# A change to a kernel

A Trainium2 kernel in raw Bass. Each change is traced through the code before it is run; then its result is given, and at the end why.

## The inputs

From the reference program:

~~~python
D_MODEL = 1024
BATCH = 1
SEQ = 1024
DEPTH = 1
D_MIX = D_MODEL
D_POOL = D_MIX // 2
POOL_WINDOWS = (2, 4, 8, 16)
N_POOL_GROUPS = len(POOL_WINDOWS)
POOL_GROUP = D_POOL // N_POOL_GROUPS
HEAD_DIM = 64
D_ATTN = D_MIX - D_POOL
N_HEADS = D_ATTN // HEAD_DIM
N_KV_HEADS = 2
GQA_GROUP = N_HEADS // N_KV_HEADS
D_KV = N_KV_HEADS * HEAD_DIM
WINDOW = 128
BLOCK = 128
IN_WIDTHS = (D_POOL, D_POOL, D_ATTN, D_KV, D_KV, D_ATTN)
D_IN = sum(IN_WIDTHS)
EPS = 1e-6
NEG_INF = -1e30
CHUNK = 64
Q_BLOCK = 128
H_FOX = 8
H_CHK = 8
W_FOX = H_FOX * HEAD_DIM
W_CHK = H_CHK * HEAD_DIM
LEFT_CHUNKS = 8
MAX_REL = 128
N_REL = 2 * MAX_REL + 1
N_BRANCH = 2
D_FF = 4 * D_MODEL
NEG = -1e30
N_IN = 3 * W_FOX + H_FOX + 3 * W_CHK + N_BRANCH * D_MODEL
SPLITS = tuple(np.cumsum([W_FOX, W_FOX, W_FOX, H_FOX, W_CHK, W_CHK, W_CHK]).tolist())
_drawn_inputs = setup_inputs
def setup_inputs(seed=0):
    out = dict(first_inputs(seed))
    for name, value in second_inputs(seed + 1).items():
        if name != "x":
            out[name + "_2"] = value
    return out
def setup_inputs(seed=0):
    import zlib
    import numpy as np
    out = dict(_drawn_inputs(seed))
    spreads = {}
    factors = {'attn_sinks': 5.432,
     'norm1_2': 8.0,
     'rel_bias_2': 3.264,
     'norm2_2': 3.597,
     'final_norm_2': 2.673}
    for name, (base, spread) in spreads.items():
        noise = np.random.default_rng([zlib.crc32(name.encode()), seed]).standard_normal(out[name].shape)
        drawn = base * np.exp(spread * noise) if base else spread * noise
        out[name] = __import__('jax').numpy.asarray(drawn.astype(out[name].dtype))
    for name, factor in factors.items():
        out[name] = (out[name] * factor).astype(out[name].dtype)
    return out
~~~

## The kernel

This version passes the check below. Parts that the changes do not touch are left out, as marked.

~~~python
from contextlib import ExitStack
import concourse.bass as bass
from concourse import mybir
ALU = mybir.AluOpType
ACT = mybir.ActivationFunctionType
F32 = mybir.dt.float32
F32R = mybir.dt.float32r
BF16 = mybir.dt.bfloat16
P = 128
S = 1024
D = 1024
NB = S // P
KT = D // P
HALF = 512
HD = 64
NH = 8
EPS = 1e-6
BIG = 1e30
# ... lines 19 to 27 left out
G_FORGET = 34
G_HEADS2 = 35
# ... lines 30 to 36 stand in the diff
HI_ELSEWHERE = 17
C_POOL, C_PGATE, C_Q, C_K, C_V, C_AGATE = 0, 512, 1024, 1536, 1664, 1792
C_QA, C_KA, C_VA, C_F, C_QC, C_KC, C_VC, C_GA, C_GB = 0, 512, 1024, 1536, 1544, 2056, 2568, 3080, 4104
# ... lines 40 to 43 left out
PAIRS = 4
# ... lines 45 to 58 left out
VALUES_PAIR, MIX_PAIR = (0, 2, 0, 0), (0, 2, 2, 2)
# ... lines 60 to 65 left out
ROOT_BANK = {1: 5, 2: 7}
SINK = 2 * P
# ... lines 68 to 74 left out
    out, first = [], 0
# ... lines 76 to 86 left out
def score_at(nk):
    parts = score_parts(nk)
    return HALF - parts[0] if len(parts) == 2 else 0
# ... lines 90 to 95 stand in the diff
    def done(self, ins):
        ins.then_inc(self.sem, 1)
        self.n += 1
    def wait(self):
        self.eng.wait_ge(self.sem, self.at + self.n)
    def loop(self, times, per, body):
        start = self.at + self.n
        with self.eng.Fori(0, times) as i:
            self.at, self.n = start + i * per, 0
            body(i)
            assert self.n == per, (self.n, per)
        self.at, self.n = start + times * per, 0
def build(nc, x, w_in, pool_w, pool_scale, attn_sinks, w_out, norm_pre, norm_post, norm1_2, w_in_2,
# ... lines 109 to 113 left out
    x1_store = nc.dram_tensor("x1_store", (P, KT, S), F32, kind="Internal").ap()
    base = (nc.sbuf_base + 31) // 32 * 32
    KB = 1024
    used = {"top": base}
    def place(name, shape, dtype, offset):
        return nc.alloc_sbuf_tensor_at(name, shape, dtype, offset=offset)
# ... lines 120 to 127 left out
    w_base = used["top"]
    w_hi = keep("w_hi", [P, 2, 4, P], F32R)
    w_lo = keep("w_lo", [P, 2, 4, P], F32R)
    h_hi = keep("h_hi", [P, KT, S], F32R)
    h_lo = keep("h_lo", [P, KT, S], F32R)
    rstd = keep("rstd", [P, S], F32)
    ident = keep("ident", [P, P], F32)
    ones = keep("ones", [P, P], F32R)
    rms = keep("rms", [P, 4, NB], F32)
    mean_w = keep("mean_w", [P, 1], F32)
    ident_b = keep("ident_b", [P, P], BF16)
    causal_b = keep("causal_b", [P, P], BF16)
    gains = keep("gains", [P, 5, KT], F32)
# ... lines 141 to 154 left out
    X = place("X", [P, KT, S], F32, X0)
    O0 = X0 + 32 * KB
    O = place("O", [P, KT, S], F32, O0)
    T0 = O0 + 32 * KB
    def t_at(name, shape, dtype, kib):
        return place(name, shape, dtype, T0 + int(kib * KB))
    sq = t_at("sq", [P, 2, S], F32, 40)
    sumsq = t_at("sumsq", [P, S], F32, 48)
    diag = [t_at("diag_hi", [P, S], F32R, 40), t_at("diag_lo", [P, S], F32R, 44)]
# ... lines 164 to 197 left out
    RAW_SET, HI_SET, LO_SET = (raw, raw_b), (w_hi, w_hi_b), (w_lo, w_lo_b)
# ... lines 199 to 203 left out
    o_hi = place("o_hi", [P, KT, S], F32R, X0)
    o_lo = place("o_lo", [P, KT, S], F32R, O0)
# ... lines 206 to 215 stand in the diff
        return ap.bitcast(F32)
    with ExitStack() as ctx:
        ps = ctx.enter_context(nc.psum_tensor("ps", [P, 8, HALF], F32))
        def pair(n):
            return ps[:, 2 * n:2 * n + 2, :].rearrange("p b n -> p (b n)")
        def bank(n, cols=HALF):
            return ps[:, n, 0:cols]
        def sem(name):
            return ctx.enter_context(nc.semaphore(name))
# ... lines 225 to 231 left out
        weights_split = sem("weights_split")
        halves_done = sem("halves_done")
        pairs_free = sem("pairs_free")
# ... lines 235 to 238 left out
        operand_ready = sem("operand_ready")
        squared = sem("squared")
        summed = sem("summed")
        mean_done = sem("mean_done")
        root_made = sem("root_made")
        diag_made = sem("diag_made")
        spread_done = sem("spread_done")
        rstd_ready = sem("rstd_ready")
# ... lines 247 to 280 left out
        x1_loaded = [sem(f"x1_loaded{k}") for k in range(KT)]
# ... lines 282 to 286 left out
        rel_stored = sem("rel_stored")
        band_stored = sem("band_stored")
# ... lines 289 to 296 stand in the diff
        y_turned = sem("y_turned")
        y_made = [sem("y_made0"), sem("y_made1")]
        out_stored = [sem(f"out_stored{n}") for n in range(4)]
        block = ctx.enter_context(nc.Block())
        w_in_v = w_in.rearrange("(k p) n -> p k n", p=P)
        w_in2_v = w_in_2.rearrange("(k p) n -> p k n", p=P)
        w_out_v = w_out.rearrange("(k p) n -> p k n", p=P)
        w_out2_v = w_out_2.rearrange("(k p) n -> p k n", p=P)
# ... lines 305 to 311 stand in the diff
                if before is not None:
                    sp.wait_ge(weights_split, before - 1)
                    sp.sem_inc(slots_begun)
                sp.dma_start(raw[:, slot], src).then_inc(raw_loaded[slot], 16)
            def chunk(g, w, col, w_second=None, first=False):
                if not isinstance(col, int):
                    col = sp.snap(col)
                for half in range(2):
                    if w_second is None:
                        src = w[:, 4 * half:4 * half + 4, bass.ds(col, P)]
                    else:
                        src = (w, w_second)[half][:, :, bass.ds(col, P)]
                    load(None if first else 2 * g + half, half, src)
# ... lines 325 to 341 left out
            for c in range(OUT1_CHUNKS + FQK_CHUNKS):
# ... lines 343 to 346 left out
                for half in range(2):
# ... lines 348 to 350 left out
                    sp.dma_start(RAW_SET[c % 2][:, half],
                                 w[:, 4 * half:4 * half + 4, col:col + P]).then_inc(sem_, 16)
            chunk(G_HEADS2 + 2, w_in2_v, C_VC)
            for g0, cols, j0 in ((G_HEADS2, (C_QC, C_KC, C_VC), 1), (G_HEADS2 + 12, (C_QA, C_KA, C_VA), 0)):
                with sp.Fori(j0, PAIRS) as j:
                    for n in range(3):
                        chunk(g0 + 3 * j + n, w_in2_v, cols[n] + j * P)
            with sp.Fori(0, 8) as i:
# ... lines 359 to 371 stand in the diff
            for n in range(4):
                sp.wait_ge(out_stored[n], 16 * (NB // 4))
        @block.gpsimd
        def _(pool):
            made = Count(pool, pool_made)
# ... lines 377 to 400 left out
            def chunk(g, first=False, raw_before=0, hi_before=0, slot_used=None):
                for half in range(2):
                    pool.wait_ge(raw_loaded[half], 16 * (g + 1 - raw_before))
                    if slot_used is not None:
                        pool.wait_ge(halves_done, slot_used + half)
                    elif not first:
                        pool.wait_ge(halves_done, 2 * g + half - 1)
                    pool.tensor_tensor(w_hi[:, half].rearrange("p k n -> p (k n)"),
                                       raw[:, half].rearrange("p k n -> p (k n)"),
                                       f32(ones[:, 0:1]).broadcast_to([P, 4 * P]), ALU.mult).then_inc(hi_made, 1)
                    pool.wait_ge(hi_made, 2 * g + half + 1 - hi_before)
                    pool.tensor_tensor(w_lo[:, half], raw[:, half], f32(w_hi[:, half]),
                                       ALU.subtract).then_inc(weights_split, 1)
            def chunks(g0, g1, **before):
                with pool.Fori(g0, g1) as g:
                    chunk(g, **before)
# ... lines 417 to 423 left out
            for c in range(1, OUT1_CHUNKS + FQK_CHUNKS):
                g, extra = G_OUT1 + c, c - OUT1_CHUNKS
                for half in range(2):
# ... lines 427 to 431 left out
                    else:
# ... lines 433 to 438 left out
                        elif extra < 0:
                            pool.wait_ge(halves_done, 2 * g + half - 3)
                        pool.tensor_tensor(hi.rearrange("p k n -> p (k n)"), src.rearrange("p k n -> p (k n)"),
                                           f32(ones[:, 0:1]).broadcast_to([P, 4 * P]), ALU.mult).then_inc(hi_made, 1)
# ... lines 443 to 449 stand in the diff
                half, kk = k // 4, k % 4
                if order is None:
                    order, slot = 2 * g + half, half
                else:
                    slot = order % 2
                if k == 0:
                    pe.wait_ge(pairs_free, g + 3 - dist_)
# ... lines 457 to 472 left out
            def chunk(g, to, dist_=2, **operand):
                for k in range(KT):
                    k_step(g, k, to, dist_, **operand)
            def mean_square(n):
                tokens = range(NB)
                if n in (1, 2):
                    pe.wait_ge(y_summed, KT * n)
                    tokens = range(4 * (n - 1), 4 * n)
                elif n == 3:
# ... lines 482 to 489 stand in the diff
                for part in range(2):
                    pe.wait_ge(diag_made, 2 * n + part + 1)
                    if n in (1, 2):
# ... lines 493 to 500 stand in the diff
                half, kk = k // 4, k % 4
                c = slice(n * HALF, (n + 1) * HALF)
# ... lines 503 to 699 left out
            with pe.Fori(1, 8) as i:
                g = G_GATES2 + 3 * i
                chunk(g, 0, dist_=2)
                chunk(g + 1, 1, dist_=3)
                chunk(g + 2, 2, dist_=3, hi=o_hi, lo=o_lo, split=3)
# ... lines 705 to 726 stand in the diff
                                      X[:, k, i * P:(i + 1) * P], ident[:])
                if ks[-1] == KT - 1:
# ... lines 729 to 735 stand in the diff
            for i in range(3):
                turn_result(i, [KT - 1])
# ... lines 738 to 745 left out
        def _(act):
# ... lines 747 to 757 left out
                load(fbias[:], forget_bias_2.rearrange("a h -> h a"))
                load(rel_in[:], rel_tail)
# ... lines 760 to 780 stand in the diff
                act.activation(q[a, hh], tmp[a], ACT.Copy, scale=-(HD ** -0.5)).then_inc(staged_hi, 1)
            def round_k(g, k, part, src=tmp):
                act.wait_ge(pairs_free, g + 3)
                hh, moved = part
                a = slice(0, HD) if hh == 0 else slice(HD, P)
                dst = slice(0, HD) if hh == moved else slice(HD, P)
                act.activation(k[dst, hh], src[a], ACT.Copy).then_inc(staged_hi, 1)
# ... lines 788 to 1007 left out
            act.wait_ge(halves_done, 2 * (G_OUT2 - 1))
            for k in range(KT):
# ... lines 1010 to 1035 stand in the diff
            act.wait_ge(scale_ready, 1)
            for i in range(1, NB, 2):
                act.wait_ge(y_turned, i + 1)
                if i >= 4:
                    act.wait_ge(out_stored[i % 4], 16)
                act.activation(y_out[:, i % 4], pair(Y_PAIR[i % 4]), ACT.Copy,
                               scale=rms[:, 2, i:i + 1]).then_inc(y_made[1], 1)
        @block.vector
        def _(dve):
            mine = Count(dve, own)
            def operand_lo(s, k, src, gain, hi=h_hi, lo=h_lo):
                dve.wait_ge(operand_hi, KT * s + k + 1)
                if gain is None:
                    ins = dve.tensor_tensor(lo[:, k], src[:, k], f32(hi[:, k]), ALU.subtract)
                else:
                    ins = dve.scalar_tensor_tensor(out=lo[:, k], in0=src[:, k], scalar=gains[:, gain, k:k + 1],
                                                   in1=f32(hi[:, k]), op0=ALU.mult, op1=ALU.subtract)
# ... lines 1053 to 1065 stand in the diff
                ms, root, y, t = (rms[:, c, 0:cols] for c in range(4))
                if n in ROOT_BANK:
                    ms, z, t = (ps[:, ROOT_BANK[n], 8 * c:8 * c + cols] for c in range(3))
# ... lines 1069 to 1076 left out
                    for part, col in enumerate((z, t)):
                        dve.tensor_tensor(diag[part][:, (n - 1) * HALF:n * HALF].rearrange("p (b n) -> p b n", n=P),
                                          ident[:].rearrange("p (a n) -> p a n", a=1).broadcast_to([P, cols, P]),
# ... lines 1080 to 1086 stand in the diff
                else:
                    mine.done(ins)
# ... lines 1089 to 1092 left out
                if n == 5:
                    dve.tensor_tensor(y, y, t, ALU.mult).then_inc(scale_ready, 1)
                    return
# ... lines 1096 to 1102 stand in the diff
                    if part == 0:
                        step(dve.tensor_tensor(t, y, f32(y_hi[:, 0:cols]), ALU.subtract))
            def step(ins):
                mine.done(ins)
                mine.wait()
# ... lines 1108 to 1458 left out
            gates(KT - 1)
            for k in range(KT - 1):
# ... lines 1461 to 1497 stand in the diff
            for i in range(0, NB, 2):
                dve.wait_ge(y_turned, i + 1)
                if i >= 4:
                    dve.wait_ge(out_stored[i % 4], 16)
                dve.tensor_scalar(y_out[:, i % 4], pair(Y_PAIR[i % 4]), rms[:, 2, i:i + 1], None,
                                  ALU.mult).then_inc(y_made[0], 1)
# ... lines 1504 to 1522 left out
    done = run_bass_kernel_spmd(nc, [arrays], core_ids=[0])
    return done.results[0]["out"]
~~~

## The check

Each version is built for the chip and then run in the instruction-level simulator with its race detector on. The run must end, and the outputs must be finite and agree with the reference within bounds. A version can fail by a data race, a semaphore race, a deadlock, NaN or inf, wrong values, a read of memory that it has not written, or a refusal by the build. The simulator fills memory that was never written with NaN and refuses most reads of bytes that still belong to an earlier tile.

## Change 1, to the kernel above

~~~diff
--- before.py
+++ after.py
@@ -30,7 +30,11 @@
 G_GATES2 = 59
 G_OUT2 = 83
 G_MLP = 91
-G_END = 155
+PAIRS_UP = 16
+W_SLOTS = 4
+ROWS = (0, 4, 1, 5, 2, 6, 3, 7)
+BANK_A, BANK_C, BANK_D = (4, 5), 6, 7
+N1, N2 = slice(0, 512), slice(512, 1024)
 OUT1_CHUNKS = 16
 FQK_CHUNKS = 3
 RAW_ELSEWHERE = 9
@@ -90,6 +94,22 @@
 UNITS = {k: units_of(k)[0] for k in (SWA, FOX, CHK)}
 GROUPS = {k: units_of(k)[1] for k in (SWA, FOX, CHK)}
 GROUP0 = {SWA: 0, CHK: PAIRS * GROUPS[SWA], FOX: PAIRS * (GROUPS[SWA] + GROUPS[CHK])}
+def weight_order():
+    order = [("P1", 0), ("P5", 0), ("P6", 0)]
+    for i in range(PAIRS_UP):
+        last = i + 1 == PAIRS_UP
+        if i:
+            order += [(f"D{j}", i - 1) for j in range(4)]
+        order += [("P2", i), ("P7", i)]
+        if not last:
+            order += [("P1", i + 1)]
+        order += [("P4", i), ("P3", i)]
+        if not last:
+            order += [("P6", i + 1), ("P5", i + 1)]
+    return order + [(f"D{j}", PAIRS_UP - 1) for j in range(4)]
+W_ORDER = weight_order()
+W_AT = {op: n for n, op in enumerate(W_ORDER)}
+P_AT = {op: n for n, op in enumerate(op for op in W_ORDER if op[0][0] == "P")}
 class Count:
     def __init__(self, eng, sem):
         self.eng, self.sem, self.at, self.n = eng, sem, 0, 0
@@ -206,10 +226,36 @@
     g_z = t_at("g_z", [P, 2, S], F32, 4)
     merge = t_at("merge", [P, KT, S], F32, 12)
     g_m = t_at("g_m", [P, 2, S], F32, 44)
-    relu = t_at("relu", [P, 2, S], F32, 32)
-    hid = t_at("hid", [P, 2, S], F32, 40)
-    u_hi = t_at("u_hi", [P, KT, S], F32R, 0)
-    u_lo = place("u_lo", [P, KT, S], F32R, O0)
+    def z_at(name, shape, dtype, kib):
+        return place(name, shape, dtype, O0 + kib * KB)
+    def in_h(name, shape, dtype, kib):
+        return place(name, shape, dtype, H0 + kib * KB)
+    H0 = w_base + 8 * KB
+    HALF_K = [P, 4, HALF]
+    b11, t1, t2, b21, t3 = ((z_at(f"{n}_hi", HALF_K, F32R, 16 * i), z_at(f"{n}_lo", HALF_K, F32R, 16 * i + 8))
+                            for i, n in enumerate(("b11", "t1", "t2", "b21", "t3")))
+    b22, t4 = ((in_h(f"{n}_hi", HALF_K, F32R, 16 * i), in_h(f"{n}_lo", HALF_K, F32R, 16 * i + 8))
+               for i, n in enumerate(("b22", "t4")))
+    OPERAND = {"P1": b11, "P2": b21, "P3": b22, "P4": t4, "P5": t1, "P6": t2, "P7": t3}
+    BLOCK_K = [P, 4, 2 * P]
+    up_1 = [z_at("up_10", BLOCK_K, F32, 80), z_at("up_11", BLOCK_K, F32, 102)]
+    up_2 = [place("up_20", BLOCK_K, F32, base), z_at("up_21", BLOCK_K, F32, 88)]
+    W_SLOT = [P, 4, P]
+    slot_hi = [z_at("slot_hi0", W_SLOT, F32R, 84), place("slot_hi1", W_SLOT, F32R, w_base),
+               place("slot_hi2", W_SLOT, F32R, w_base + 2 * KB), in_h("slot_hi3", W_SLOT, F32R, 48)]
+    slot_lo = [z_at("slot_lo0", W_SLOT, F32R, 86), place("slot_lo1", W_SLOT, F32R, w_base + 4 * KB),
+               place("slot_lo2", W_SLOT, F32R, w_base + 6 * KB), in_h("slot_lo3", W_SLOT, F32R, 50)]
+    t1_f, t2_f, t3_f = (z_at(f"{n}_f", [P, HALF], F32, 88 + 2 * i) for i, n in enumerate(("t1", "t2", "t3")))
+    t4_f = [z_at("t4_f0", [P, HALF], F32, 92), in_h("t4_f1", [P, HALF], F32, 62)]
+    hid_hi_t = in_h("hid_hi_t", [P, 2, S], F32R, 32)
+    hid_lo_t = in_h("hid_lo_t", [P, 2, S], F32R, 40)
+    s1_t = [in_h("s1_0", [P, HALF], F32, 52), in_h("s1_1", [P, HALF], F32, 54)]
+    down_raw = [in_h("down_raw0", [P, 2, 2 * P], F32, 56), in_h("down_raw1", [P, 2, 2 * P], F32, 58)]
+    sum_up = in_h("sum_up", W_SLOT, F32, 60)
+    r_t = z_at("r_t", [P, 2, S], F32, 94)
+    sq_m = z_at("sq_m", [P, 2, S], F32, 94)
+    diag_m = [in_h("diag_m_hi", [P, S], F32R, 32), in_h("diag_m_lo", [P, S], F32R, 36)]
+    sumsq_m = z_at("sumsq_m", [P, S], F32, 102)
     y_out = t_at("y_out", [P, 4, D], F32, 0)
     x_in = place("x_in", [P, NB, D], F32, O0)
     def f32(ap):
@@ -289,8 +335,28 @@
         branch_hi = sem("branch_hi")
         branch_ready = sem("branch_ready")
         merged = sem("merged")
-        hid_hi = sem("hid_hi")
-        hidden_ready = sem("hidden_ready")
+        u_mid = sem("u_mid")
+        u_hi_made = sem("u_hi_made")
+        u_lo_made = sem("u_lo_made")
+        t4_mid = sem("t4_mid")
+        t4_hi_made = sem("t4_hi_made")
+        t4_ready = sem("t4_ready")
+        b22_hi_made = sem("b22_hi_made")
+        b22_ready = sem("b22_ready")
+        up_1_loaded = [sem("up_1_loaded0"), sem("up_1_loaded1")]
+        up_2_loaded = [sem("up_2_loaded0"), sem("up_2_loaded1")]
+        down_loaded = [sem("down_loaded0"), sem("down_loaded1")]
+        slot_hi_made = sem("slot_hi_made")
+        w_made = sem("w_made")
+        p_done = sem("p_done")
+        down_done = sem("down_done")
+        s1_made = sem("s1_made")
+        c_read = sem("c_read")
+        d_read = sem("d_read")
+        r_made = sem("r_made")
+        hid_hi_made = sem("hid_hi_made")
+        hid_ready = sem("hid_ready")
+        x_added = sem("x_added")
         x_gained = sem("x_gained")
         mean_read = sem("mean_read")
         scale_ready = sem("scale_ready")
@@ -305,7 +371,7 @@
         wa_v = w_branch_a_2.rearrange("(k p) n -> p k n", p=P)
         wb_v = w_branch_b_2.rearrange("(k p) n -> p k n", p=P)
         up_v = w_up_2.rearrange("(k p) n -> p k n", p=P)
-        down_v = w_down_2.rearrange("(c k p) n -> c p k n", k=KT, p=P)
+        down_v = w_down_2.rearrange("(k p) n -> p k n", p=P)
         @block.sync
         def _(sp):
             def load(before, slot, src):
@@ -359,13 +425,37 @@
                 chunk(G_GATES2 + 3 * i, w_in2_v, C_GA + i * P)
                 chunk(G_GATES2 + 3 * i + 1, w_in2_v, C_GB + i * P)
                 chunk(G_GATES2 + 3 * i + 2, wa_v, i * P, w_second=wb_v)
-            with sp.Fori(0, 8) as i:
-                chunk(G_OUT2 + i, w_out2_v, i * P)
-            for c in range(4):
-                with sp.Fori(0, 8) as i:
-                    chunk(G_MLP + 16 * c + i, up_v, c * D + i * P)
-                with sp.Fori(0, 8) as i:
-                    chunk(G_MLP + 16 * c + 8 + i, down_v[c], i * P)
+            with sp.Fori(0, 4) as i:
+                chunk(G_OUT2 + 2 * i, w_out2_v, i * P)
+                chunk(G_OUT2 + 2 * i + 1, w_out2_v, (i + 4) * P)
+            def load_up(i):
+                if i >= 2:
+                    sp.wait_ge(w_made, W_AT["P3", i - 2] + 1)
+                elif i == 0:
+                    sp.wait_ge(merged, KT)
+                else:
+                    sp.wait_ge(mean_done, 5)
+                    sp.wait_ge(u_lo_made, 20)
+                cols = slice(2 * P * i, 2 * P * (i + 1))
+                sp.dma_start(up_1[i % 2][:], up_v[:, 0:4, cols]).then_inc(up_1_loaded[i % 2], 16)
+                if i == 0:
+                    sp.wait_ge(weights_split, 2 * G_MLP)
+                sp.dma_start(up_2[i % 2][:], up_v[:, 4:8, cols]).then_inc(up_2_loaded[i % 2], 16)
+            def load_down(i):
+                for j in range(4):
+                    n = 4 * i + j
+                    if n >= 2:
+                        before_last = (f"D{(n - 2) % 4}", (n - 2) // 4)
+                        sp.wait_ge(w_made, W_AT[before_last] + 1)
+                    sp.dma_start(down_raw[n % 2][:], down_v[:, 2 * i:2 * i + 2, 2 * P * j:2 * P * (j + 1)]
+                                 ).then_inc(down_loaded[n % 2], 16)
+            load_up(0)
+            load_up(1)
+            for i in range(1, PAIRS_UP):
+                if i + 1 < PAIRS_UP:
+                    load_up(i + 1)
+                load_down(i - 1)
+            load_down(PAIRS_UP - 1)
             for i in range(NB):
                 sp.wait_ge(y_made[i % 2], i // 2 + 1)
                 sp.dma_start(out[0, i * P:(i + 1) * P, :], y_out[:, i % 4]).then_inc(out_stored[i % 4], 16)
@@ -443,7 +533,70 @@
                         pool.wait_ge(hi_made, 2 * (G_OUT1 + 1) + (half + 1 if c == 1 else c + 1))
                     pool.tensor_tensor(lo, src, f32(hi), ALU.subtract).then_inc(weights_split, 1)
             chunk(G_HEADS2 + 2, raw_before=RAW_ELSEWHERE, hi_before=HI_ELSEWHERE, slot_used=2 * (G_OUT1 + 14) + 1)
-            chunks(G_HEADS2 + 3, G_END, raw_before=RAW_ELSEWHERE, hi_before=HI_ELSEWHERE)
+            chunks(G_HEADS2 + 3, G_MLP, raw_before=RAW_ELSEWHERE, hi_before=HI_ELSEWHERE)
+            def split_to_slot(op, src):
+                n = W_AT[op]
+                slot = n % W_SLOTS
+                if n >= W_SLOTS:
+                    name, i = W_ORDER[n - W_SLOTS]
+                    if name[0] == "P":
+                        pool.wait_ge(p_done, P_AT[name, i] + 1)
+                    else:
+                        pool.wait_ge(down_done, 8 * i + 2 * int(name[1]) + 2)
+                elif slot:
+                    pool.wait_ge(halves_done, 2 * G_MLP - (1 if slot == 1 else 0))
+                if src.shape[1] == 2:
+                    hi = slot_hi[slot][:].rearrange("p (k a) n -> p k (a n)", k=2)
+                    lo = slot_lo[slot][:].rearrange("p (k a) n -> p k (a n)", k=2)
+                    one = f32(ones[:, 0:1]).rearrange("p (a b) -> p a b", a=1).broadcast_to([P, 2, 2 * P])
+                else:
+                    hi, lo = slot_hi[slot][:], slot_lo[slot][:]
+                    one = f32(ones[:, 0:1]).rearrange("p (a b) -> p a b", a=1).broadcast_to([P, 4, P])
+                pool.tensor_tensor(hi, src, one, ALU.mult).then_inc(slot_hi_made, 1)
+                pool.wait_ge(slot_hi_made, n + 1)
+                pool.tensor_tensor(lo, src, f32(hi), ALU.subtract).then_inc(w_made, 1)
+            def block(i, row, col):
+                t = (up_1, up_2)[col - 1][i % 2]
+                return t[:, :, (row - 1) * P:row * P]
+            def combine(dst, a, b, op):
+                made.done(pool.tensor_tensor(dst, a, b, op))
+                made.wait()
+            def sums(i):
+                pool.wait_ge(up_2_loaded[i % 2], 16 * (i // 2 + 1))
+                pool.wait_ge(w_made, W_AT["P1", i] + 1)
+                if i == 0:
+                    pool.wait_ge(halves_done, 2 * G_MLP)
+                combine(sum_up[:], block(i, 2, 1), block(i, 2, 2), ALU.add)
+                combine(block(i, 2, 1), block(i, 2, 1), block(i, 1, 1), ALU.subtract)
+                combine(block(i, 1, 1), sum_up[:], block(i, 1, 1), ALU.subtract)
+            pool.wait_ge(up_1_loaded[0], 16)
+            split_to_slot(("P1", 0), block(0, 1, 1))
+            sums(0)
+            split_to_slot(("P5", 0), sum_up[:])
+            split_to_slot(("P6", 0), block(0, 1, 1))
+            for i in range(PAIRS_UP):
+                for j in range(4 if i else 0):
+                    n = 4 * (i - 1) + j
+                    pool.wait_ge(down_loaded[n % 2], 16 * (n // 2 + 1))
+                    split_to_slot((f"D{j}", i - 1), down_raw[n % 2][:])
+                split_to_slot(("P2", i), block(i, 1, 2))
+                split_to_slot(("P7", i), block(i, 2, 1))
+                if i + 1 < PAIRS_UP:
+                    pool.wait_ge(up_1_loaded[(i + 1) % 2], 16 * ((i + 1) // 2 + 1))
+                    split_to_slot(("P1", i + 1), block(i + 1, 1, 1))
+                split_to_slot(("P4", i), block(i, 2, 2))
+                pool.wait_ge(w_made, W_AT["P2", i] + 1)
+                combine(block(i, 1, 2), block(i, 1, 2), block(i, 1, 1), ALU.subtract)
+                split_to_slot(("P3", i), block(i, 1, 2))
+                if i + 1 < PAIRS_UP:
+                    pool.wait_ge(w_made, W_AT["P5", i] + 1)
+                    sums(i + 1)
+                    split_to_slot(("P6", i + 1), block(i + 1, 1, 1))
+                    split_to_slot(("P5", i + 1), sum_up[:])
+            for j in range(4):
+                n = 4 * (PAIRS_UP - 1) + j
+                pool.wait_ge(down_loaded[n % 2], 16 * (n // 2 + 1))
+                split_to_slot((f"D{j}", PAIRS_UP - 1), down_raw[n % 2][:])
         @block.tensor
         def _(pe):
             def k_step(g, k, to, dist_, hi=h_hi, lo=h_lo, ready=None, split=None, order=None):
@@ -482,8 +635,9 @@
                     pe.wait_ge(x1_summed, 2 * KT)
                 else:
                     pe.wait_ge(summed, KT * (1 + max(n - 3, 0)))
+                sums, to = (sumsq, 6) if n < 4 else (sumsq_m, 0 if n == 4 else 6)
                 for i, b in enumerate(tokens):
-                    mm = pe.matmul(ps[:, 6, i:i + 1], sumsq[:, b * P:(b + 1) * P], mean_w[:],
+                    mm = pe.matmul(ps[:, to, i:i + 1], sums[:, b * P:(b + 1) * P], mean_w[:],
                                    start=True, stop=True)
                 mm.then_inc(mean_done, 1)
             def spread_rms(n):
@@ -493,8 +647,9 @@
                         mm = pe.matmul(bank(8 - n), ones[:], diag[part][:, (n - 1) * HALF:n * HALF],
                                        start=part == 0, stop=part == 1)
                         continue
+                    d, to = (diag, 6) if n < 4 else (diag_m, 2)
                     for b in range(2):
-                        mm = pe.matmul(bank(6 + b), ones[:], diag[part][:, b * HALF:(b + 1) * HALF],
+                        mm = pe.matmul(bank(to + b), ones[:], d[part][:, b * HALF:(b + 1) * HALF],
                                        start=part == 0, stop=part == 1)
                 mm.then_inc(spread_done, 1)
             def half_step(k, n, to, w1, w2):
@@ -705,22 +860,81 @@
             with pe.Fori(0, 4) as i:
                 chunk(G_OUT2 + 2 * i, 0, ready=(operand_ready, 3 * KT + 1))
                 chunk(G_OUT2 + 2 * i + 1, 1)
-            for c in range(4):
-                def up(i, b):
-                    chunk(G_MLP + 16 * c + 2 * i + b, b, hi=u_hi, lo=u_lo, ready=(operand_ready, 4 * KT + 1))
-                first = 0
-                if c == 0:
-                    up(0, 0)
-                    mean_square(4)
-                    up(0, 1)
+            def product(name, i, to, first=True):
+                n = W_AT[name, i]
+                hi, lo = slot_hi[n % W_SLOTS], slot_lo[n % W_SLOTS]
+                b_hi, b_lo = OPERAND[name]
+                pe.wait_ge(w_made, n + 1)
+                for k in range(4):
+                    if i == 0:
+                        if name == "P4":
+                            pe.wait_ge(t4_ready, k + 1)
+                        elif name == "P3":
+                            pe.wait_ge(b22_ready, k + 1)
+                        else:
+                            pe.wait_ge(u_lo_made, 5 * k + {"P1": 1, "P5": 2, "P2": 3, "P6": 4, "P7": 5}[name])
+                    o = bank(to)
+                    pe.matmul(o, hi[:, k], b_hi[:, k], start=first and k == 0, stop=False, skip_group_check=not first)
+                    pe.matmul(o, hi[:, k], b_lo[:, k], start=False, stop=False, skip_group_check=not first)
+                    mm = pe.matmul(o, lo[:, k], b_hi[:, k], start=False, stop=first and k == 3,
+                                   skip_group_check=not first)
+                mm.then_inc(p_done, 1)
+            def first_of_a(i):
+                if i >= 2:
+                    pe.wait_ge(r_made, 4 * (i - 2) + (1 if i > 2 else 4))
+                product("P1", i, BANK_A[i % 2])
+            def first_of_d(i):
+                if i:
+                    pe.wait_ge(d_read, 3 * i)
+                product("P6", i, BANK_D)
+            def first_of_c(i):
+                if i:
+                    pe.wait_ge(c_read, 2 * i)
+                product("P5", i, BANK_C)
+            def down(i):
+                pe.wait_ge(hid_ready, 4 * i + 4)
+                for q in range(8):
+                    n, m = W_AT[f"D{q // 2}", i], 8 * i + q
+                    hi = slot_hi[n % W_SLOTS][:].rearrange("p (k a) n -> p k a n", k=2)
+                    lo = slot_lo[n % W_SLOTS][:].rearrange("p (k a) n -> p k a n", k=2)
+                    if q % 2 == 0:
+                        pe.wait_ge(w_made, n + 1)
+                    if m >= 2:
+                        pe.wait_ge(x_added, m - 1)
+                    else:
+                        pe.wait_ge(rstd_ready, 3)
+                    for k in range(2):
+                        w1, w2 = hi[:, k, q % 2], lo[:, k, q % 2]
+                        for b in range(2):
+                            c = slice(b * HALF, (b + 1) * HALF)
+                            o = bank(2 * (q % 2) + b)
+                            pe.matmul(o, w1, hid_hi_t[:, k, c], start=k == 0, stop=False)
+                            pe.matmul(o, w1, hid_lo_t[:, k, c], start=False, stop=False)
+                            mm = pe.matmul(o, w2, hid_hi_t[:, k, c], start=False, stop=k == 1)
+                    mm.then_inc(down_done, 1)
+            first_of_a(0)
+            first_of_c(0)
+            mean_square(4)
+            first_of_d(0)
+            for i in range(PAIRS_UP):
+                if i:
+                    down(i - 1)
+                pe.wait_ge(s1_made, i + 1)
+                product("P2", i, BANK_A[i % 2], first=False)
+                pe.wait_ge(d_read, 3 * i + 1)
+                product("P7", i, BANK_D, first=False)
+                if i == 0:
                     spread_rms(4)
-                    first = 1
-                with pe.Fori(first, 4) as i:
-                    up(i, 0)
-                    up(i, 1)
-                with pe.Fori(0, 4) as i:
-                    chunk(G_MLP + 16 * c + 8 + 2 * i, 0, ready=(hidden_ready, KT * c + 1))
-                    chunk(G_MLP + 16 * c + 9 + 2 * i, 1)
+                if i + 1 < PAIRS_UP:
+                    first_of_a(i + 1)
+                pe.wait_ge(d_read, 3 * i + 2)
+                product("P4", i, BANK_D, first=False)
+                pe.wait_ge(c_read, 2 * i + 1)
+                product("P3", i, BANK_C, first=False)
+                if i + 1 < PAIRS_UP:
+                    first_of_d(i + 1)
+                    first_of_c(i + 1)
+            down(PAIRS_UP - 1)
             def turn_result(i, ks):
                 for k in ks:
                     mm = pe.transpose(ps[:, 2 * Y_PAIR[i % 4] + k // 4, (k % 4) * P:(k % 4 + 1) * P],
@@ -729,7 +943,7 @@
                     mm.then_inc(y_turned, 1)
             pe.wait_ge(x_gained, KT - 1)
             turn_result(0, range(KT - 1))
-            pe.wait_ge(pairs_free, G_END + 2)
+            pe.wait_ge(x_added, 8 * PAIRS_UP)
             for i in (1, 2):
                 turn_result(i, range(KT - 1))
             pe.wait_ge(x_gained, KT)
@@ -760,21 +974,24 @@
             def operand_hi_k(k, src, gain, hi=h_hi):
                 scale = 1.0 if gain is None else gains[:, gain, k:k + 1]
                 act.activation(hi[:, k], src[:, k], ACT.Copy, scale=scale).then_inc(operand_hi, 1)
-            def square(n, k, src):
+            def square(n, k, src, row=None):
+                row = k if row is None else row
                 if KT * n + k >= 2:
                     act.wait_ge(summed, KT * n + k - 1)
-                act.activation(sq[:, k % 2], src[:, k], ACT.Square).then_inc(squared, 1)
-            def inverse_rms(n, readers):
+                act.activation((sq_m if n else sq)[:, k % 2], src[:, row], ACT.Square).then_inc(squared, 1)
+            def inverse_rms(n, readers, between=None):
                 act.wait_ge(mean_done, n + 1)
                 cols = 4 if n in (1, 2) else NB
-                act.activation(rms[:, 1, 0:cols], bank(6, cols), ACT.Sqrt,
+                act.activation(rms[:, 1, 0:cols], bank(0 if n == 4 else 6, cols), ACT.Sqrt,
                                bias=eps_col[:, 0:1]).then_inc(root_made, 1)
                 if n in (1, 2, 5):
                     return
+                if between is not None:
+                    between()
                 act.wait_ge(spread_done, n + 1)
                 if readers is not None:
                     act.wait_ge(*readers)
-                act.activation(rstd[:], pair(3), ACT.Copy).then_inc(rstd_ready, 1)
+                act.activation(rstd[:], pair(1 if n == 4 else 3), ACT.Copy).then_inc(rstd_ready, 1)
             def round_q(g, q, hh):
                 act.wait_ge(pairs_free, g + 3)
                 a = slice(0, HD) if hh == 0 else slice(HD, P)
@@ -1010,26 +1227,63 @@
                 act.wait_ge(merged, k + 1)
                 operand_hi_k(k, merge, None)
             act.wait_ge(halves_done, 2 * G_OUT2)
+            for k in ROWS:
+                act.dma_start(X[:, k], x1_store[:, k]).then_inc(x1_loaded[k], 16)
+            for j, row in enumerate(ROWS):
+                kk, scale = row % 4, gains[:, 3, row:row + 1]
+                act.wait_ge(pairs_free, G_OUT2 + j + 3)
+                if row < 4:
+                    act.activation(b11[0][:, kk], X[:, row, N1], ACT.Copy, scale=scale).then_inc(u_hi_made, 1)
+                    act.wait_ge(u_mid, 3 * kk + 1)
+                    mine.done(act.activation(t1_f[:], t1_f[:], ACT.Copy, scale=scale))
+                    mine.wait()
+                    act.activation(t1[0][:, kk], t1_f[:], ACT.Copy).then_inc(u_hi_made, 1)
+                else:
+                    act.activation(b21[0][:, kk], X[:, row, N1], ACT.Copy, scale=scale).then_inc(u_hi_made, 1)
+                    act.wait_ge(u_mid, 3 * kk + 2)
+                    act.activation(t2[0][:, kk], t2_f[:], ACT.Copy).then_inc(u_hi_made, 1)
+                    act.wait_ge(u_mid, 3 * kk + 3)
+                    act.activation(t3[0][:, kk], t3_f[:], ACT.Copy).then_inc(u_hi_made, 1)
+                square(1, j, X, row=row)
+            def keep_first(i):
+                act.wait_ge(p_done, P_AT["P1", i] + 1)
+                if i >= 2:
+                    act.wait_ge(d_read, 3 * (i - 1))
+                elif i == 0:
+                    act.wait_ge(halves_done, 2 * G_MLP)
+                act.activation(s1_t[i % 2][:], bank(BANK_A[i % 2]), ACT.Copy).then_inc(s1_made, 1)
+            def hidden(i, n, f, c):
+                act.wait_ge(r_made, n + 1)
+                r = r_t[:, f, c]
+                mine.done(act.activation(r, r, ACT.Square))
+                mine.wait()
+                if i:
+                    act.wait_ge(down_done, 8 * i)
+                act.activation(hid_hi_t[:, f, c], r, ACT.Copy).then_inc(hid_hi_made, 1)
+            def late_operands():
+                keep_first(0)
+                for k in range(4):
+                    act.wait_ge(t4_mid, k + 1)
+                    act.activation(t4[0][:, k], t4_f[k % 2][:], ACT.Copy).then_inc(t4_hi_made, 1)
+                    act.activation(b22[0][:, k], X[:, k + 4, N2], ACT.Copy,
+                                   scale=gains[:, 3, k + 4:k + 5]).then_inc(b22_hi_made, 1)
+            inverse_rms(4, (pairs_free, G_OUT2 + 2), between=late_operands)
+            for i in range(PAIRS_UP):
+                if i == 0:
+                    keep_first(1)
+                    hidden(0, 0, 1, N2)
+                    hidden(0, 1, 1, N1)
+                    hidden(0, 2, 0, N2)
+                    hidden(0, 3, 0, N1)
+                    continue
+                hidden(i, 4 * i, 0, N1)
+                hidden(i, 4 * i + 1, 1, N2)
+                if i + 1 < PAIRS_UP:
+                    keep_first(i + 1)
+                hidden(i, 4 * i + 2, 1, N1)
+                hidden(i, 4 * i + 3, 0, N2)
             for k in range(KT):
-                act.dma_start(X[:, k], x1_store[:, k]).then_inc(x1_loaded[k], 16)
-            for k in range(KT):
-                act.wait_ge(pairs_free, G_OUT2 + k + 3)
-                operand_hi_k(k, X, 3, u_hi)
-                square(1, k, X)
-            inverse_rms(4, (pairs_free, G_OUT2 + 2))
-            for c in range(4):
-                def up(i):
-                    for b in range(2):
-                        g = G_MLP + 16 * c + 2 * i + b
-                        act.wait_ge(pairs_free, g + 3)
-                        mine.done(act.activation(hid[:, b], relu[:, b], ACT.Square))
-                        mine.wait()
-                        act.wait_ge(halves_done, 2 * (G_MLP + 16 * c))
-                        act.activation(h_hi[:, bass.ds(2 * i + b, 1)].rearrange("p a n -> p (a n)"),
-                                       hid[:, b], ACT.Copy).then_inc(hid_hi, 1)
-                mine.loop(4, 2, up)
-            for k in range(KT):
-                act.wait_ge(pairs_free, G_END - KT + k + 3)
+                act.wait_ge(x_added, 8 * (PAIRS_UP - 1) + k + 1)
                 square(2, k, X)
                 act.activation(X[:, k], X[:, k], ACT.Copy, scale=gains[:, 4, k:k + 1]).then_inc(x_gained, 1)
             inverse_rms(5, None)
@@ -1053,13 +1307,14 @@
                 ins.then_inc(operand_ready, 1)
             def add_square(n, k):
                 dve.wait_ge(squared, KT * n + k + 1)
+                sums, squares = (sumsq_m, sq_m) if n else (sumsq, sq)
                 if k == 0:
                     if n:
                         dve.wait_ge(mean_done, n + 3)
-                    dve.tensor_copy(sumsq[:], sq[:, 0]).then_inc(summed, 1)
+                    dve.tensor_copy(sums[:], squares[:, 0]).then_inc(summed, 1)
                 else:
                     dve.wait_ge(summed, KT * n + k)
-                    dve.tensor_tensor(sumsq[:], sumsq[:], sq[:, k % 2], ALU.add).then_inc(summed, 1)
+                    dve.tensor_tensor(sums[:], sums[:], squares[:, k % 2], ALU.add).then_inc(summed, 1)
             def inverse_root(n):
                 dve.wait_ge(root_made, n + 1)
                 cols = 4 if n in (1, 2) else NB
@@ -1080,7 +1335,7 @@
                                           col.rearrange("p (b a) -> p b a", a=1).broadcast_to([P, cols, P]),
                                           ALU.mult).then_inc(diag_made, 1)
                     return
-                ins = dve.tensor_scalar(ms, bank(6, cols), EPS, None, ALU.add)
+                ins = dve.tensor_scalar(ms, bank(0 if n == 4 else 6, cols), EPS, None, ALU.add)
                 if n == 5:
                     ins.then_inc(mean_read, 1)
                     dve.wait_ge(mean_read, 1)
@@ -1096,7 +1351,7 @@
                 step(dve.tensor_tensor(y, y, t, ALU.mult))
                 step(dve.tensor_scalar(y_hi[:, 0:cols], y, 1.0, None, ALU.mult))
                 for part, col in enumerate((f32(y_hi[:, 0:cols]), t)):
-                    dve.tensor_tensor(diag[part][:].rearrange("p (b n) -> p b n", n=P),
+                    dve.tensor_tensor((diag_m if n == 4 else diag)[part][:].rearrange("p (b n) -> p b n", n=P),
                                       ident[:].rearrange("p (a n) -> p a n", a=1).broadcast_to([P, cols, P]),
                                       col.rearrange("p (b a) -> p b a", a=1).broadcast_to([P, cols, P]),
                                       ALU.mult).then_inc(diag_made, 1)
@@ -1461,37 +1716,139 @@
                 operand_lo(5, k, merge, None)
             merge_branches(KT - 1)
             operand_lo(5, KT - 1, merge, None)
-            def add_to_residual(g, to, n):
-                dve.wait_ge(halves_done, 2 * g + 2)
-                row = X[:, bass.ds(n, 1)].rearrange("p a n -> p (a n)")
-                dve.tensor_tensor(row, pair(to), row, ALU.add).then_inc(pairs_free, 1)
+            for j, row in enumerate(ROWS):
+                kk, scale = row % 4, gains[:, 3, row:row + 1]
+                dve.wait_ge(x1_loaded[row], 16)
+                dve.wait_ge(halves_done, 2 * (G_OUT2 + j) + 2)
+                dve.tensor_tensor(X[:, row], pair(j % 2), X[:, row], ALU.add).then_inc(pairs_free, 1)
+                dve.wait_ge(pairs_free, G_OUT2 + j + 3)
+                if row < 4:
+                    if kk:
+                        dve.wait_ge(u_lo_made, 5 * kk)
+                        dve.wait_ge(u_mid, 3 * kk)
+                    dve.tensor_tensor(t1_f[:], X[:, row, N2], X[:, row, N1], ALU.subtract).then_inc(u_mid, 1)
+                    dve.wait_ge(u_hi_made, 5 * kk + 1)
+                    dve.scalar_tensor_tensor(out=b11[1][:, kk], in0=X[:, row, N1], scalar=scale, in1=f32(b11[0][:, kk]),
+                                             op0=ALU.mult, op1=ALU.subtract).then_inc(u_lo_made, 1)
+                    dve.wait_ge(u_hi_made, 5 * kk + 2)
+                    dve.tensor_tensor(t1[1][:, kk], t1_f[:], f32(t1[0][:, kk]), ALU.subtract).then_inc(u_lo_made, 1)
+                else:
+                    dve.scalar_tensor_tensor(out=t2_f[:], in0=X[:, row, N2], scalar=scale, in1=t1_f[:],
+                                             op0=ALU.mult, op1=ALU.subtract).then_inc(u_mid, 1)
+                    dve.wait_ge(u_mid, 3 * kk + 2)
+                    dve.scalar_tensor_tensor(out=t3_f[:], in0=X[:, kk, N1], scalar=gains[:, 3, kk:kk + 1], in1=t2_f[:],
+                                             op0=ALU.mult, op1=ALU.subtract).then_inc(u_mid, 1)
+                    dve.wait_ge(u_hi_made, 5 * kk + 3)
+                    dve.scalar_tensor_tensor(out=b21[1][:, kk], in0=X[:, row, N1], scalar=scale, in1=f32(b21[0][:, kk]),
+                                             op0=ALU.mult, op1=ALU.subtract).then_inc(u_lo_made, 1)
+                    dve.wait_ge(u_hi_made, 5 * kk + 4)
+                    dve.tensor_tensor(t2[1][:, kk], t2_f[:], f32(t2[0][:, kk]), ALU.subtract).then_inc(u_lo_made, 1)
+                    dve.wait_ge(u_hi_made, 5 * kk + 5)
+                    dve.wait_ge(u_mid, 3 * kk + 3)
+                    dve.tensor_tensor(t3[1][:, kk], t3_f[:], f32(t3[0][:, kk]), ALU.subtract).then_inc(u_lo_made, 1)
+                add_square(1, j)
+            dve.wait_ge(halves_done, 2 * G_MLP)
+            inverse_root(4)
+            def keep_v(i):
+                dve.wait_ge(p_done, P_AT["P6", i] + 1)
+                dve.wait_ge(s1_made, i + 1)
+                if i:
+                    dve.wait_ge(hid_ready, 4 * i)
+                dve.tensor_tensor(r_t[:, 0, N2], bank(BANK_D), s1_t[i % 2][:], ALU.add).then_inc(d_read, 1)
+            def keep_u3(i):
+                dve.wait_ge(p_done, P_AT["P7", i] + 1)
+                dve.tensor_tensor(r_t[:, 1, N2], bank(BANK_D), s1_t[i % 2][:], ALU.add).then_inc(d_read, 1)
+            def add_22(i):
+                dve.wait_ge(d_read, 3 * i + 2)
+                dve.tensor_tensor(r_t[:, 1, N2], bank(BANK_C), r_t[:, 1, N2], ALU.add).then_inc(c_read, 1)
+            def add_21(i):
+                dve.wait_ge(p_done, P_AT["P4", i] + 1)
+                dve.tensor_tensor(r_t[:, 1, N1], bank(BANK_D), s1_t[i % 2][:], ALU.add).then_inc(d_read, 1)
+            def add_12(i):
+                dve.wait_ge(p_done, P_AT["P3", i] + 1)
+                dve.tensor_tensor(r_t[:, 0, N2], bank(BANK_C), r_t[:, 0, N2], ALU.add).then_inc(c_read, 1)
+            def relu_sum(f, c, read, n):
+                dve.wait_ge(read, n)
+                dve.scalar_tensor_tensor(out=r_t[:, f, c], in0=r_t[:, f, c], scalar=0.0, in1=rstd[:, c],
+                                         op0=ALU.max, op1=ALU.mult).then_inc(r_made, 1)
+            def relu_11(i):
+                dve.wait_ge(p_done, P_AT["P2", i] + 1)
+                dve.scalar_tensor_tensor(out=r_t[:, 0, N1], in0=bank(BANK_A[i % 2]), scalar=0.0, in1=rstd[:, N1],
+                                         op0=ALU.max, op1=ALU.mult).then_inc(r_made, 1)
+            def rest(n, f, c):
+                dve.wait_ge(hid_hi_made, n + 1)
+                dve.tensor_tensor(hid_lo_t[:, f, c], r_t[:, f, c], f32(hid_hi_t[:, f, c]),
+                                  ALU.subtract).then_inc(hid_ready, 1)
+            def t4_sum(k):
+                if k >= 2:
+                    dve.wait_ge(t4_ready, k - 1)
+                step(dve.scalar_tensor_tensor(out=t4_f[k % 2][:], in0=X[:, k + 4, N1], scalar=gains[:, 3, k + 4:k + 5],
+                                              in1=f32(t2[0][:, k]), op0=ALU.mult, op1=ALU.subtract))
+                dve.tensor_tensor(t4_f[k % 2][:], t4_f[k % 2][:], f32(t2[1][:, k]), ALU.subtract).then_inc(t4_mid, 1)
+            def t4_rest(k):
+                dve.wait_ge(t4_hi_made, k + 1)
+                dve.tensor_tensor(t4[1][:, k], t4_f[k % 2][:], f32(t4[0][:, k]), ALU.subtract).then_inc(t4_ready, 1)
+            def b22_rest(k):
+                dve.wait_ge(b22_hi_made, k + 1)
+                dve.scalar_tensor_tensor(out=b22[1][:, k], in0=X[:, k + 4, N2], scalar=gains[:, 3, k + 4:k + 5],
+                                         in1=f32(b22[0][:, k]), op0=ALU.mult, op1=ALU.subtract).then_inc(b22_ready, 1)
+            def add_down(i, q):
+                m = 8 * i + q
+                dve.wait_ge(down_done, m + 1)
+                if m >= 8:
+                    dve.wait_ge(x_added, m - 7)
+                dve.tensor_tensor(X[:, q], pair(q % 2), X[:, q], ALU.add).then_inc(x_added, 1)
+            dve.wait_ge(u_lo_made, 20)
+            dve.wait_ge(halves_done, 2 * G_MLP)
+            t4_sum(0)
+            t4_sum(1)
+            dve.wait_ge(mean_done, 5)
+            keep_v(0)
+            t4_rest(0)
+            t4_sum(2)
+            t4_rest(1)
+            t4_sum(3)
+            keep_u3(0)
+            t4_rest(2)
+            t4_rest(3)
+            for k in range(4):
+                b22_rest(k)
+            add_22(0)
+            add_21(0)
+            add_12(0)
+            dve.wait_ge(rstd_ready, 3)
+            relu_sum(1, N2, c_read, 1)
+            relu_sum(1, N1, d_read, 3)
+            relu_sum(0, N2, c_read, 2)
+            relu_11(0)
+            rest(0, 1, N2)
+            rest(1, 1, N1)
+            rest(2, 0, N2)
+            rest(3, 0, N1)
+            keep_v(1)
+            dve.wait_ge(b22_ready, 4)
+            dve.wait_ge(t4_ready, 4)
+            dve.wait_ge(pairs_free, G_MLP + 2)
+            for i in range(1, PAIRS_UP):
+                for q in range(8):
+                    add_down(i - 1, q)
+                dve.wait_ge(hid_ready, 4 * i)
+                relu_11(i)
+                keep_u3(i)
+                add_22(i)
+                relu_sum(1, N2, c_read, 2 * i + 1)
+                rest(4 * i, 0, N1)
+                add_21(i)
+                relu_sum(1, N1, d_read, 3 * i + 3)
+                rest(4 * i + 1, 1, N2)
+                add_12(i)
+                relu_sum(0, N2, c_read, 2 * i + 2)
+                rest(4 * i + 2, 1, N1)
+                rest(4 * i + 3, 0, N2)
+                if i + 1 < PAIRS_UP:
+                    keep_v(i + 1)
             for k in range(KT):
-                dve.wait_ge(x1_loaded[k], 16)
-                add_to_residual(G_OUT2 + k, k % 2, k)
-                operand_lo(6, k, X, 3, u_hi, u_lo)
-                add_square(1, k)
-            inverse_root(4)
-            for c in range(4):
-                with dve.Fori(0, 4) as i:
-                    for b in range(2):
-                        g = G_MLP + 16 * c + 2 * i + b
-                        dve.wait_ge(halves_done, 2 * g + 2)
-                        dve.wait_ge(rstd_ready, 3)
-                        dve.scalar_tensor_tensor(out=relu[:, b], in0=pair(b), scalar=0.0, in1=rstd[:],
-                                                 op0=ALU.max, op1=ALU.mult).then_inc(pairs_free, 1)
-                        dve.wait_ge(hid_hi, KT * c + 2 * i + b + 1)
-                        row = bass.ds(2 * i + b, 1)
-                        dve.tensor_tensor(h_lo[:, row].rearrange("p a n -> p (a n)"), hid[:, b],
-                                          f32(h_hi[:, row].rearrange("p a n -> p (a n)")),
-                                          ALU.subtract).then_inc(hidden_ready, 1)
-                if c < 3:
-                    with dve.Fori(0, 4) as i:
-                        for b in range(2):
-                            g = G_MLP + 16 * c + 8 + 2 * i + b
-                            dve.wait_ge(pairs_free, g + 2)
-                            add_to_residual(g, b, 2 * i + b)
-            for k in range(KT):
-                add_to_residual(G_END - KT + k, k % 2, k)
+                add_down(PAIRS_UP - 1, k)
                 add_square(2, k)
             inverse_root(5)
             dve.wait_ge(scale_ready, 1)
~~~

### Trace

1. Hunks, in order.
 - Constants: `G_END` goes; 16 pairs, 4 weight slots, `ROWS`, banks A=(4,5), C=6, D=7, and the order tables `W_AT` and `P_AT`.
 - Placements: old MLP buffers go; new ones lie over O/T (`z_at`), over `h_hi`/`h_lo` (`in_h`), over `w_base` and at `base`.
 - Semaphores: two go, about 25 come. `down_v` is reshaped.
 - SP: out2 columns interleave; `load_up` and `load_down` are new.
 - Pool: `split_to_slot`, `sums`, in-place combines.
 - PE: `product`, `down`; mean 4 moves to bank 0, spread 4 to banks 2 and 3.
 - ACT and DVE: operand production, `keep_*`, `hidden`, `relu_*`, `rest`, `add_down`; `sq_m`, `sumsq_m`, `diag_m` serve late means.

2. Layout. `HALF_K` is 8 KiB, so the five operand pairs fill z 0–80. Then `up_10` 80–84, slot 0 84–88, `up_21` 88–92 (over `t1_f`, `t2_f`), `t3_f` and `t4_f0` 92–94, `r_t` and `sq_m` 94–102, `up_11` and `sumsq_m` 102–106. In H: b22 0–16, t4 16–32, hidden 32–48 (`diag_m` 32–40), slot 3 48–52, `s1` 52–56, `down_raw` 56–60, `sum_up` 60–62, `t4_f1` 62–64. H is 64 KiB, exactly filled. The top is T0+74 KiB; X0 is set in left-out lines, as are earlier tenants above T0+52, so the total cannot be formed.

3. Algebra: is it Winograd's form? `sum_up` = A21+A22 = S1; block 21 becomes A21−A11 = −S3; block 11 becomes S1−A11 = S2; block 12 becomes A12−S2 = S4. Operands: t1 = B12−B11, t2 = B22−t1, t3 = B11−t2 = B12−B22 (negative of T3), t4 = B21−t2 (negative). P7's two signs cancel and P4 enters as plus. `keep_v` = P6+P1; `keep_u3` = bank D (P6+P7)+P1; `add_22` adds P5; `add_21` reads D with P4; `add_12` reads C = P5+P3. All four outputs are right. `rstd` scales only finished quarters, after combination, so its difference between tokens does no harm.

4. Does ACT's in-place scaling of `t1_f` precede its use? DVE waits `u_hi_made` 5kk+2, which ACT raises after `mine.wait()`. For kk=1, overwriting `t1_f` waits `u_lo_made` 5 and `u_mid` 3, covering all readers. Counts per kk are five hi, five lo, three mid; `product`'s 5k+{1,2,3,4,5} matches the order b11, t1, b21, t2, t3.

5. Weight order. Pool writes P1,P5,P6, then (D0–D3),P2,P7,P1',P4,P3,P6',P5'. `W_ORDER` has the same list; PE consumes P1,P5,P6, then down,P2,P7,P1',P4,P3,`first_of_d`,`first_of_c`, identical. Slot reuse: n=4 (P7) waits P1; n=9 (P5 of pair 1) waits P1 of pair 1; n=10 (D0) waits P4; n=14 waits D0 through `down_done` 2. Every wait names an earlier PE operation. First use of slots 1 and 2 waits for the matching `halves_done`, and slot 3 for 2*G_MLP.

6. In-place weight hazards. `sums(i)` waits `w_made` of P1(i) before changing block 11, and P5(i−1) before changing `sum_up`. Block 12 changes only after P2's `w_made`. `load_up(i)` waits P3(i−2), the last split from both buffers; P4 precedes it. `load_up(1)` waits `mean_done` 5 and `u_lo_made` 20, which frees `sumsq_m`, `t1_f` and `t2_f`. `load_up(0)` waits `merged` KT for `g_m`, and `weights_split` 2*G_MLP for the raw buffer. The declaration of raw is left out.

7. SP against Pool: can they block? SP at i=1 issues `load_up(2)` after P3(0), then D loads 0 and 1, then D loads 2 and 3 after D0 and D1. Pool at i=1 wants exactly D0..D3, P2, P7, then the already issued P1(2). SP at i=2 waits P3(1), which Pool reaches without further loads. At i=15 no up load follows; the final D loads match 60..63. Each buffer's semaphore has one load in flight, satisfying the Trainium skill's DMA page on not sharing a completion semaphore between in-flight transfers.

8. PSUM. Bank 4: P1 starts, ACT copies `s1`, P2 waits `s1_made`, and `relu_11` waits P2. P1(2) waits `r_made` 4 (`relu_11` is fourth in pair 0); P1(3) waits 5 (first in pair 1). Bank 7: P7 waits 3i+1, P4 3i+2, P6(i+1) 3i+3. Bank 6: P3 waits 2i+1, P5(i+1) 2i+2. Could a start between P1 and P2 clear the accumulation bits? The Trainium skill's PSUM page says a start clears its whole bank; between those products no other start hits banks 4 to 7, since mean 4 uses bank 0 and its spread banks 2 and 3. The outputs of `down` in banks 0 and 1 (m=0) and 2 and 3 (m=1) wait `rstd_ready` 3, behind the mean's two readers and the rstd copy. Later m waits `x_added` m−1, the add of m−2. DVE's mean read follows `root_made`, so ACT and DVE do not meet in bank 0.

9. Start-up deadlock. ACT waits `mean_done` 5, takes sqrt, then `keep_first(0)`, then `t4_mid`. DVE does `inverse_root(4)`, `t4_sum(0)`, `t4_sum(1)`, then `keep_v(0)`, needing P6 and `s1_made` 1. PE issues P6 after the mean without needing ACT. Then P2, P7 (`d_read` 1), spread, P1(1). `t4_sum(2)` needs `t4_ready` 1, obtained from ACT's first hi. P4 and P3 follow `t4_ready` and `b22_ready` 4. `keep_first(1)` needs P1(1), already issued. No cycle.

10. Steady state, i=7. DVE first takes `add_down(6,·)`; `down(6)` needs `hid_ready` 28, given in iteration 6. ACT overwrites the hidden only after `down_done` 56. `keep_first(7)` ran in ACT iteration 6 after `d_read` 18, the last use of its `s1` by pair 5. The order of `r_made` is (0,N1),(1,N2),(1,N1),(0,N2) on both engines; pair 0 uses (1,N2),(1,N1),(0,N2),(0,N1) on both. `keep_v(8)` waits `hid_ready` 32 before reusing `r_t`.

11. Residual X. `add_down` waits its own earlier write (m−7). Before the first, `b22_ready` 4 and `t4_ready` 4 finish operand reads, and `pairs_free` G_MLP+2 = 93 equals 83+7+3, the last out2 add.

12. Tail. `square(2,k)` waits `x_added` 121+k, after which `r_t` is dead, so `sq_m` is free; `up_11`'s last reads precede P3(15). Mean 5 waits `summed` 24, uses bank 6. `diag_m` was read before ACT's first hidden write, through `spread_done`. `turn_result(0)` may run beside m=127 in pair 1; `Y_PAIR` is left out.

13. Operand rules: Pool touches only SBUF, each DVE instruction has at most one PSUM tensor, matmul outputs are 512 wide, partitions start at 0. `down`'s view (k a) n agrees with Pool's writing, and q=2j+a selects row q. The local `block` in Pool's function does not disturb the outer decorator.

14. Weighing: no fault found. The riskiest new access is `up_11` loaded over `sumsq_m`, closed by `sp.wait_ge(mean_done, 5)`. Left over are unseen tenants and the space above T0+52 KiB, then extra rounding in the sums. The forecast is a pass.

Verdict before the run: it passes the check (chance of passing: 77 in 100).

### Result

The version passed the check.

## Why change 1 passed

A near version read memory that it had not written, or went out of bounds:

~~~text
RuntimeError: Attempt to read data for sbuf tensor diag_m_hi_171 (id: 128) accessed memory that's potentially conflicting with
  - r_t_169 (line 139, 
~~~

From that version to this one:

~~~diff
--- before.py
+++ after.py
@@ -255,5 +255,5 @@
     r_t = z_at("r_t", [P, 2, S], F32, 94)
     sq_m = z_at("sq_m", [P, 2, S], F32, 94)
-    diag_m = [z_at("diag_m_hi", [P, S], F32R, 94), z_at("diag_m_lo", [P, S], F32R, 98)]
+    diag_m = [in_h("diag_m_hi", [P, S], F32R, 32), in_h("diag_m_lo", [P, S], F32R, 36)]
     sumsq_m = z_at("sumsq_m", [P, S], F32, 102)
     y_out = t_at("y_out", [P, 4, D], F32, 0)
@@ -1748,4 +1748,5 @@
                     dve.tensor_tensor(t3[1][:, kk], t3_f[:], f32(t3[0][:, kk]), ALU.subtract).then_inc(u_lo_made, 1)
                 add_square(1, j)
+            dve.wait_ge(halves_done, 2 * G_MLP)
             inverse_root(4)
             def keep_v(i):
@@ -1802,5 +1803,5 @@
             t4_sum(0)
             t4_sum(1)
-            dve.wait_ge(spread_done, 4)
+            dve.wait_ge(mean_done, 5)
             keep_v(0)
             t4_rest(0)
~~~

The risky place is `diag_m`. DVE writes it in `inverse_root(4)`, but PE reads it late: `spread_rms(4)` is issued after P7(0), which waits `d_read` 1, and that increment is `keep_v(0)`. So `keep_v(0)` always writes `r_t[:, 0, N2]` before the spread reads `diag_m`.

The near version put `diag_m_hi` at z 94–98, inside `r_t` at 94–102; `keep_v(0)` writes 96–98. Its message names exactly these two: a read of `diag_m_hi` whose bytes conflict with `r_t`. Its `dve.wait_ge(spread_done, 4)` gave no cover: `spread_rms(4)` raises the count to 5, as ACT's `spread_done, n + 1` shows. Waiting for 5 there would close a cycle with `d_read` 1 (not run).

What keeps it right is the new placement, `in_h("diag_m_hi", ..., 32)` and 36. Those bytes were `h_lo`, dead after the last out2 product, and later become `hid_hi_t`, which ACT first writes in `hidden` after `inverse_rms(4)` has waited `spread_done` 5.

The two changed waits only restate order: the last `ROWS` trip already waited `halves_done` 2*90+2 = 182 = 2*`G_MLP`, and `inverse_root(4)` waits `root_made`, which ACT raises after `mean_done` 5. The deciding rule, that bytes must not be rewritten before their reader, comes from the message.

On a chip. No chip run of this version is shown, and a pass in the simulator leaves that open.

The trace in hindsight. Step 12 decided most of it: `diag_m` is read before ACT's first hidden write, through `spread_done`. Step 9 set out the `d_read` 1 chain but did not tie it to `r_t`. No step closed `diag_m`'s write over the old `h_lo`; `halves_done` 182 does.

Step 8 is false where it says "between those products no other start hits banks 4 to 7": P5(0) starts bank 6 and P6(0) starts bank 7 between P1(0) and P2(0). What holds is that no other start hits P1's own bank there. Step 13's "matmul outputs are 512 wide" is too broad: the outputs of `mean_square`, `ps[:, to, i:i+1]`, are one column wide; the limit of one bank holds all the same.

Step 14 named `up_11` over `sumsq_m` as riskiest; the near run shows `diag_m` against `r_t` was. The pass settles, for the simulator, the doubts about space, unseen tenants and rounding. Steps 2, 6 and 12 left their left-out lines open.

To carry over. When a scratch buffer is placed over another buffer, find its last reader in that engine's issue order and check that no write of the next buffer to the shared bytes is itself a prerequisite of that reader; a wait on the semaphore that the reader raises covers it only if the count includes the reader's own increment.
